# A change to a kernel

A Trainium2 kernel in Tile. Each change is traced through the code before it is run; then its result is given, and at the end why.

## The inputs

From the reference program:

~~~python
D_MODEL = 1024
BATCH = 1
SEQ = 1024
DEPTH = 1
FOX_HEADS = 8
FOX_HEAD_DIM = 64
FOX_WIDTH = FOX_HEADS * FOX_HEAD_DIM
RET_HEADS = 4
RET_HEAD_DIM = 128
RET_WIDTH = RET_HEADS * RET_HEAD_DIM
MIX_WIDTH = FOX_WIDTH + RET_WIDTH
D_FF = 4 * D_MODEL
Q_BLOCK = 128
RET_CHUNK = 128
ROPE_BASE = 10000.0
EPS = 1e-6
N_MOD = 6
IN_COLS = 4 * FOX_WIDTH + FOX_HEADS + 4 * RET_WIDTH
kernel_name = "hybrid_fox_retention_adaln_block"
_drawn_inputs = setup_inputs
def setup_inputs(seed: int = 0) -> dict:
    key = jax.random.key(seed)
    ks = jax.random.split(key, 16)
    nrm = jax.random.normal
    f32 = jnp.float32
    return {
        "x": nrm(ks[0], (BATCH, SEQ, D_MODEL), f32),
        "c": nrm(ks[1], (BATCH, D_MODEL), f32),
        "w_ada": nrm(ks[2], (DEPTH, D_MODEL, N_MOD * D_MODEL), f32) * (0.5 * D_MODEL ** -0.5),
        "b_ada": nrm(ks[3], (DEPTH, N_MOD * D_MODEL), f32) * 0.02,
        "w_in": nrm(ks[4], (DEPTH, D_MODEL, IN_COLS), f32) * D_MODEL ** -0.5,
        "b_forget": 2.0 + 0.5 * nrm(ks[5], (DEPTH, FOX_HEADS), f32),
        "q_norm_gain": 1.0 + 0.05 * nrm(ks[6], (DEPTH, FOX_HEAD_DIM), f32),
        "k_norm_gain": 1.0 + 0.05 * nrm(ks[7], (DEPTH, FOX_HEAD_DIM), f32),
        "fox_out_gain": 1.0 + 0.05 * nrm(ks[8], (DEPTH, FOX_HEADS, FOX_HEAD_DIM), f32),
        "ret_out_gain": 1.0 + 0.05 * nrm(ks[9], (DEPTH, RET_HEADS, RET_HEAD_DIM), f32),
        "w_out": nrm(ks[10], (DEPTH, MIX_WIDTH, D_MODEL), f32) * MIX_WIDTH ** -0.5,
        "w_mlp_in": nrm(ks[11], (DEPTH, D_MODEL, D_FF), f32) * D_MODEL ** -0.5,
        "w_mlp_out": nrm(ks[12], (DEPTH, D_FF, D_MODEL), f32) * D_FF ** -0.5,
    }
def setup_inputs(seed=0):
    import zlib
    import numpy as np
    out = dict(_drawn_inputs(seed))
    spreads = {}
    factors = {'b_forget': 2.821,
     'q_norm_gain': 8.0,
     'k_norm_gain': 8.0,
     'fox_out_gain': 8.0,
     'ret_out_gain': 8.0}
    for name, (base, spread) in spreads.items():
        noise = np.random.default_rng([zlib.crc32(name.encode()), seed]).standard_normal(out[name].shape)
        drawn = base * np.exp(spread * noise) if base else spread * noise
        out[name] = __import__('jax').numpy.asarray(drawn.astype(out[name].dtype))
    for name, factor in factors.items():
        out[name] = (out[name] * factor).astype(out[name].dtype)
    return out
~~~

## The kernel

This version passes the check below. Parts that the changes do not touch are left out, as marked.

~~~python
import math
from contextlib import ExitStack
import numpy as np
import concourse.bass as bass
import concourse.tile as tile
from concourse import mybir
from concourse.masks import make_identity
from concourse._compat import with_exitstack
F32 = mybir.dt.float32
F32R = mybir.dt.float32r
AF = mybir.ActivationFunctionType
ALU = mybir.AluOpType
AX = mybir.AxisListType
PSUM = bass.MemoryType.PSUM
DRAM = bass.MemoryType.DRAM
P = 128
S = 1024
D = 1024
NT = S // P
NK = D // P
FH, FD = 8, 64
RH, RD = 4, 128
FW = FH * FD
RW = RH * RD
DFF = 4 * D
EPS = 1e-6
OFF_FL = 4 * FW
OFF_R = OFF_FL + FH
CH = 512
NEG = -3.0e38
GAMMA = [1.0 - 2.0 ** (-5.0 - h) for h in range(RH)]
def _log1p_coefs(deg=10):
    k = np.arange(200)
    node = 0.5 + 0.5 * np.cos(np.pi * (k + 0.5) / 200)
    p = np.polynomial.chebyshev.Chebyshev.fit(node, np.log1p(node) / node, deg, domain=[0, 1])
    return [float(v) for v in p.convert(kind=np.polynomial.Polynomial).coef]
# ... lines 37 to 56 left out
):
    nc = tc.nc
    V, A, G, T, Q = nc.vector, nc.scalar, nc.gpsimd, nc.tensor, nc.sync
    cp = ctx.enter_context(tc.tile_pool(name="cp", bufs=1))
    wp = ctx.enter_context(tc.tile_pool(name="wp", bufs=1))
    dp = ctx.enter_context(tc.tile_pool(name="dp", bufs=1, space=DRAM))
    def tagged(tag, bufs):
        def make(shape, name, dt=F32):
            return wp.tile(shape, dt, tag=tag, name=name, bufs=bufs)
        return make
    s8 = tagged("s8", 18)
    mr = tagged("mr", 2)
# ... lines 69 to 73 left out
    def f32(ap):
        return ap.bitcast(F32)
    ident = cp.tile([P, P], F32, name="ident")
    make_identity(nc, ident)
    tri = cp.tile([P, P], F32, name="tri")
    G.memset(tri, 1.0)
    G.affine_select(out=tri, in_=tri, compare_op=ALU.is_ge, fill=0.0, base=0, pattern=[[1, P]], channel_multiplier=-1)
    sm = cp.tile([P, 210], F32, name="sm")
    used = [0]
    def cols(n):
        used[0] += n
        return sm[:, used[0] - n : used[0]]
# ... lines 86 to 94 left out
    def mod(m, k):
        return mcol[:, 8 * m + k : 8 * m + k + 1]
    rows_d = dp.tile([2, D], F32, name="rows_d")
    z_d = dp.tile([FH, S], F32, name="z_d")
    lf_d = dp.tile([FH, S], F32, name="lf_d")
    nc_d = dp.tile([FH, S], F32, name="nc_d")
    gf_d = dp.tile([S, FW], F32, name="gf_d")
    mixr_d = dp.tile([NT // 2, P, 4 * CH], F32, name="mixr_d")
    x2_d = [dp.tile([P, 2 * D], F32, name=f"x2_d{n}") for n in range(4)]
    u_d = [[dp.tile([P, 4 * CH], F32, name=f"u_d{q}{n}") for n in range(4)] for q in range(4)]
    wd_d = [[dp.tile([P, 4 * CH], F32, name=f"wd_d{q}{n}") for n in range(4)] for q in range(4)]
    def rsqrt_(ap, n):
        G.tensor_tensor(ap, ap, mhalf.to_broadcast([P, n]), op=ALU.pow)
    def split_w(raw_ap, h_ap, l_ap, eng=V):
        A.copy(h_ap, raw_ap)
        return eng.tensor_tensor(l_ap, raw_ap, f32(h_ap), op=ALU.subtract)
    px = ctx.enter_context(tc.tile_pool(name="px", bufs=1, space=PSUM))
    pT = ctx.enter_context(tc.tile_pool(name="pT", bufs=2, space=PSUM))
    pA = ctx.enter_context(tc.tile_pool(name="pA", bufs=1, space=PSUM))
    p1 = ExitStack()
    pb = p1.enter_context(tc.tile_pool(name="pb", bufs=4, space=PSUM))
    def xbank(name):
        return px.tile([P, CH], F32, tag="x", name=name)
    def bank(name):
        return pb.tile([P, CH], F32, tag="b", name=name)
    def tbank(name):
        return pT.tile([P, CH], F32, tag="T", name=name)
    def abank(name):
        return pA.tile([P, CH], F32, tag="A", name=name)
    turn = [tbank, tbank, abank]
    def rbank(name):
        turn.append(turn.pop(0))
        return turn[-1](name)
# ... lines 128 to 132 left out
    def load_ada_m(k):
        ada_m[k] = s8([P, 8, 2, P], f"wam{k}")
        for m in range(2):
            Q.dma_start(ada_m[k][:, :, m, :], wada_v[:, :, m * D + k * P : m * D + (k + 1) * P])
# ... lines 137 to 139 left out
    def load_x(g):
        xg[g] = s8([P, 2, D], f"x{g}")
        for i in range(2):
            Q.dma_start(xg[g][:, i, :], x_v[g][:, i, :])
    def load_first_w():
        wr = raw([P, 2, CH], "wr_first")
        Q.dma_start(wr, win_v[:, 0:2, OFF_R + 3 * RW : OFF_R + 4 * RW])
        early.append(wr)
# ... lines 148 to 155 left out
    V.tensor_tensor(c_act, c_act, c_sb, op=ALU.mult)
# ... lines 157 to 161 left out
    def ada_sum(w):
        for j in range(2):
            V.tensor_scalar(w[:, j], w[:, j], c_act[:, j : j + 1], None, op0=ALU.mult)
        for j in range(2, 8):
            a = w[:, j % 2]
            V.scalar_tensor_tensor(a, w[:, j], c_act[:, j : j + 1], a, op0=ALU.mult, op1=ALU.add)
    def ada_cols(w, ms, k, n):
        ps = xbank(f"mps{ms[0]}_{k}")
        for i, m in enumerate(ms):
            for j in range(n):
                T.matmul(ps[:, i : i + 1], w[:, j, i, :], ones, start=(j == 0), stop=(j == n - 1))
        for i, m in enumerate(ms):
            V.tensor_tensor(mod(m, k), ps[:, i : i + 1], bT[:, 8 * m + k : 8 * m + k + 1], op=ALU.add)
    def ada_stages(m, k, n):
        w = (mr if n > 1 else ra)([P, 8, n * P], f"wa{m}_{k}")
        def load():
            at = m * D + k * P
            tc.keep_in_program_order(A.dma_start(w, wada_v[:, :, at : at + n * P]))
        def sums():
            tc.keep_in_program_order(V.tensor_scalar(w[:, 0], w[:, 0], c_act[:, 0:1], None, op0=ALU.mult))
            for j in range(1, 8):
                V.scalar_tensor_tensor(w[:, 0], w[:, j], c_act[:, j : j + 1], w[:, 0], op0=ALU.mult, op1=ALU.add)
        def cols_():
            ps = xbank(f"mps{m}_{k}")
            for i in range(n):
                T.matmul(ps[:, i : i + 1], w[:, 0, i * P : (i + 1) * P], ones, start=True, stop=True)
            at = slice(8 * m + k, 8 * m + k + n)
            V.tensor_tensor(mcol[:, at], ps[:, 0:n], bT[:, at], op=ALU.add)
        return load, sums, cols_
    def norm_x(t):
        xt = xg[t // 2][:, t % 2, :]
        rr = r_x[:, t : t + 1]
        A.activation(ra([P, D], f"xsq{t}"), xt, AF.Square, accum_out=rr)
        V.tensor_scalar(rr, rr, 1.0 / D, EPS, op0=ALU.mult, op1=ALU.add)
        rsqrt_(rr, 1)
        V.tensor_scalar(xt, xt, rr, None, op0=ALU.mult)
    hT = {}
    def make_hT(k, half):
# ... lines 200 to 208 left out
        for dst in (h32, ht[:, 0, hs]):
            A.activation(dst, tp, AF.Identity, bias=mod(0, k), scale=mod(1, k))
        V.tensor_tensor(ht[:, 1, hs], h32, f32(ht[:, 0, hs]), op=ALU.subtract)
    def load_win(k, col, name):
        wr = raw([P, 2, CH], f"wr_{name}_{k}")
        Q.dma_start(wr, win_v[:, k : k + 2, col : col + CH])
        return wr
# ... lines 216 to 235 left out
    def proj_block(name, col, evac, hook=None):
        for half in range(2):
            proj_group(name, col, half, evac, hook)
    def copy_out(t, dst, src):
        if t % 2 == 0:
            A.copy(dst, src)
        else:
            V.tensor_copy(dst, src)
    nat = {}
    def nat_tile(name, t):
        if (name, t // 4) not in nat:
            nat[name, t // 4] = s8([P, 4, CH], f"{name}{t // 4}")
        return nat[name, t // 4][:, t % 4, :]
    fox = {}
    def fox_tile(name, n):
        if (name, n) not in fox:
            fox[name, n] = s8([P, 2, NT, P], f"{name}{n}")
        return fox[name, n]
    def fox_pair_of(name, pr):
        return fox[name, pr // 2][:, pr % 2]
# ... lines 256 to 275 left out
    def evac_rope(name):
        def go(t, ps):
# ... lines 278 to 292 left out
            G.tensor_tensor(as_, dv, cs[:, t, 64:128].unsqueeze(1).to_broadcast([P, 2 * RH, 64]), op=ALU.mult)
            V.tensor_tensor(dv[:, 0::2, :], ac[:, 0::2, :], as_[:, 1::2, :], op=ALU.subtract)
            V.tensor_tensor(dv[:, 1::2, :], as_[:, 0::2, :], ac[:, 1::2, :], op=ALU.add)
        return go
    def pinned(dst, src):
        tc.keep_in_program_order(Q.dma_start(dst, src))
    def load_gain(g):
        t = f4([P, CH], f"gain_{g.tensor.name}")
        Q.dma_start(t, g.partition_broadcast(P))
        return t
    def evac_rg(t, ps):
        d = nat_tile("gr", t)
        A.activation(d, ps, AF.Sigmoid)
        V.tensor_tensor(d, ps, d, op=ALU.mult)
        G.tensor_tensor(d, d, tabs["ret"], op=ALU.mult)
    def evac_og(t, ps):
        sg = t2([P, CH], f"sgf{t}")
        A.activation(sg, ps, AF.Sigmoid)
        G.tensor_tensor(sg, sg, tabs["fox"], op=ALU.mult)
        Q.dma_start(gf_d[t * P : (t + 1) * P, :], sg)
    def forget_logits():
# ... lines 314 to 318 left out
        V.tensor_copy(wf, wfr)
        V.tensor_tensor(wf[:, :, 32:40], wfr[:, :, 0:8], f32(wf[:, :, 0:8]), op=ALU.subtract)
        zz = s8([P, 2, S], "zz")
        z, zl = zz[:, 0, :], zz[:, 1, :]
# ... lines 323 to 331 left out
    def log_gates():
        W = S // 16
# ... lines 334 to 337 left out
        V.tensor_scalar(zz, zz, 0.0, None, op0=ALU.min)
# ... lines 339 to 344 left out
        G.tensor_tensor(p_, p_, e, op=ALU.mult)
        G.tensor_tensor(p_, zz, p_, op=ALU.subtract)
        Q.dma_start(lf_d.rearrange("h (a w) -> (h a) w", w=W), p_)
    def forget_cumsum():
        cc = s8([P, 2, S], "cc")
        Q.dma_start(cc[:FH, 0, :], lf_d)
        V.tensor_tensor_scan(
            cc[:FH, 1, :], ones[:FH, :].to_broadcast([FH, S]), cc[:FH, 0, :], 0.0, op0=ALU.mult, op1=ALU.subtract
        )
        Q.dma_start(nc_d, cc[:FH, 1, :])
    mix_ret = {}
    def retention():
        st = None
        for ch in range(NT):
# ... lines 359 to 420 left out
            A.copy(mx[:, 0, :], mp)
            V.tensor_tensor(mx[:, 1, :], mp, f32(mx[:, 0, :]), op=ALU.subtract)
            if ch % 2:
                Q.dma_start(mixr_d[ch // 2], f32(mix_ret[ch // 2].rearrange("p c m e -> p (c m e)")))
# ... lines 425 to 428 left out
    def plan(at, n, d_sum, d_col):
        m, k = cols_left[0]
        del cols_left[:n]
        stages = []
        def begin():
            stages.extend(ada_stages(m, k, n))
            stages[0]()
        todo[at].append(begin)
        todo[at + d_sum].append(lambda: stages[1]())
        todo[at + d_col].insert(0, lambda: stages[2]())
    for n in range(10):
        plan(4 * n, 2, 4, 7)
# ... lines 441 to 444 left out
    def ada_hook(k):
        for step in todo.pop(0) if todo else ():
            step()
    def ret_hook(n):
        def go(k):
            ada_hook(k)
            for _ in range(n):
                next(ret, None)
        return go
    def ahead(stage):
        def go(k):
            if k == 0:
                stage(0)
            if k + 1 < NK:
                stage(k + 1)
        return go
    def first_stage(k):
        if k + 4 < NK:
            load_ada_m(k + 4)
        if k in (4, 5):
            load_x(k - 2)
        if k == 6:
            tabs["ret"] = load_gain(ret_gain)
        ada_sum(ada_m[k])
        V.tensor_tensor(ada_m[k][:, 0], ada_m[k][:, 0], ada_m[k][:, 1], op=ALU.add)
        ada_cols(ada_m[k], [0, 1], k, 1)
        make_hT(k, 0)
# ... lines 472 to 474 left out
    for t in range(4, NT):
        norm_x(t)
    proj_group("rg", OFF_R + 3 * RW, 1, evac_rg, ahead(lambda k: make_hT(k, 1)))
    pinned(rc, rconst)
    for r in range(2):
# ... lines 480 to 491 left out
    def evac_rv(t, ps):
        copy_out(t, nat_tile("rv", t), ps)
# ... lines 494 to 501 left out
    ROWS = ((lo, hi), (hi, lo))
# ... lines 503 to 508 left out
    def prep_pair(pr):
        klt, kt, qt, wh = (s8([P, 2, S], f"{name}{pr}", dt) for name, dt in (("kl", F32R), ("kt", F32R), ("qt", F32R), ("wh", F32)))
        split = {}
        def part(name, half):
            if half:
                if name == "fk":
# ... lines 515 to 522 left out
            if name == "fk":
                A.copy(hd[:, hs], tp)
                V.tensor_tensor(rest[:, hs], tp, f32(hd[:, hs]), op=ALU.subtract)
            else:
                A.activation(hd[:, hs], tp, AF.Identity, scale=qkg)
                V.scalar_tensor_tensor(rest[:, hs], tp, qkg, f32(hd[:, hs]), op0=ALU.mult, op1=ALU.subtract)
            if half:
                return
# ... lines 531 to 539 left out
            for n in range(2):
                Q.dma_start(wh[:, n, :], nc_d[2 * pr + n, :].partition_broadcast(P))
        return (klt, kt, qt, wh), [lambda name=name, half=half: part(name, half) for name in ("fk", "fq") for half in (1, 0)]
    def first_pair(pr):
        klt, kt, qt, wh = (s8([P, 2, S], f"{name}{pr}", dt) for name, dt in (("kl", F32R), ("kt", F32R), ("qt", F32R), ("wh", F32)))
        rests = []
        for n in range(2):
            Q.dma_start(wh[:, n, :], nc_d[2 * pr + n, :].partition_broadcast(P))
        def part(name, half):
            tp = rbank(f"{name}p{pr}{half}")
            for i in range(4):
                T.transpose(tp[:, i * P : (i + 1) * P], fox_pair_of(name, pr)[:, half * 4 + i, :], ident)
            hs = slice(half * CH, (half + 1) * CH)
            if name == "fk":
                for n, (own, _) in enumerate(ROWS):
                    A.copy(kt[own, n, hs], tp[own, :])
                for n, (own, _) in enumerate(ROWS):
                    V.tensor_tensor(klt[own, n, hs], tp[own, :], f32(kt[own, n, hs]), op=ALU.subtract)
            else:
                if half:
# ... lines 560 to 562 left out
                for n, (own, _) in enumerate(ROWS):
                    V.scalar_tensor_tensor(
                        rests[0][own, hs], tp[own, :], qkg[own, :], f32(qt[own, n, hs]), op0=ALU.mult, op1=ALU.subtract
                    )
            if half:
                return
            for n, (own, oth) in enumerate(ROWS):
# ... lines 570 to 572 left out
                else:
                    Q.dma_start(f32(qt[oth, n, :]), f32(rests[0][own, :]))
        return (klt, kt, qt, wh), [lambda name=name, half=half: part(name, half) for name in ("fk", "fq") for half in (1, 0)]
    for _ in ret:
        pass
    parts = []
    def prep_hook(k):
        nonlocal ops
        ada_hook(k)
        if k == 0:
            ops, made = first_pair(0)
            parts.extend(made)
        elif k % 2 == 0:
            parts.pop(0)()
# ... lines 587 to 590 left out
    for n, m in enumerate((2, 5)):
# ... lines 592 to 595 left out
        Q.dma_start(rows_d[n, :].rearrange("(k p) -> k p", p=P), gs)
    for part in parts:
        part()
    p1.close()
    p2 = ExitStack()
    pS = p2.enter_context(tc.tile_pool(name="pS", bufs=2, space=PSUM))
    pV = p2.enter_context(tc.tile_pool(name="pV", bufs=2, space=PSUM))
    turn2 = [tbank, lambda name: pV.tile([P, CH], F32, tag="V", name=name)]
    def score_units(pr, i, ops, den, ps):
        klt, kt, qt, wh = ops
        W = (i + 1) * P
        dg = slice(i * P, W)
        mcs = [(nm2[n][:, i : i + 1], ma2[n][:, i % 4 : i % 4 + 1]) for n in range(2)]
        def unit(c0):
# ... lines 610 to 615 left out
            sp = [pS.tile([P, CH], F32, tag="S", name=f"S{pr}{n}{i}{c0}")[:, : c_.stop - c0] for n in range(2)]
# ... lines 617 to 629 left out
            def exps():
                for n in range(2):
                    A.activation(
                        ps[n][:, :W], ps[n][:, :W], AF.Exp, bias=mcs[n][0], scale=-1.0,
                        accum_out=den[:, 2 * i + n : 2 * i + n + 1],
                    )
            return exps
        return [lambda c0=c0: unit(c0) for c0 in range(0, W, CH)]
    def value_unit(pr, gg, ps, av, j2):
        js = (j2, j2 + 1)
        pts = {}
        def turned():
            for j in js:
                i0 = max(j - 2 * gg, 0)
                tp = turn2[j2 // 2 % 2](f"pt{pr}{gg}{j}").rearrange("p (n q) -> p n q", n=2)
                for n in range(2):
                    for i in range(i0, 2):
                        T.transpose(tp[:, n, i * P : (i + 1) * P], ps[i][n][:, j * P : (j + 1) * P], ident)
                pts[j] = r2([P, 2, 2 * P], f"pT{pr}{gg}{j}")
                (V.tensor_copy if j % 2 else A.copy)(pts[j][:, :, i0 * P :], tp[:, :, i0 * P :])
        def times():
            for j in js:
                i0 = max(j - 2 * gg, 0)
                at = slice(gg % 2 * 2 * P + i0 * P, (gg % 2 + 1) * 2 * P)
                for n, (own, _) in enumerate(ROWS):
                    T.matmul(
                        av[own, at],
                        fox_pair_of("fv", pr)[:, j, n * FD : (n + 1) * FD],
                        pts[j][:, n, i0 * P :],
                        start=(j == 0),
                        stop=(j == 2 * gg + 1),
                    )
        return turned, times
    def load_gate(pr):
        gt2[pr] = (raw if pr < 3 else ra)([P, NT, P], f"gt{pr}")
        Q.dma_start(gt2[pr], gf_d[:, pr * P : (pr + 1) * P].rearrange("(t p) d -> p t d", p=P))
    def finish_half(pr, g, av, den):
        gt = gt2[pr][:, 4 * g : 4 * g + 4, :]
        at = t2([P, CH], f"avT{pr}{g}")
# ... lines 669 to 673 left out
        V.scalar_tensor_tensor(dn, dn, EPS, dn, op0=ALU.mult, op1=ALU.mult)
        box = []
        def rows():
            nb = xbank(f"nb{pr}{g}")
            for i in range(4):
                T.transpose(nb[:, i * P : (i + 1) * P], at[:, i * P : (i + 1) * P], ident)
            box.append(nb)
            A.activation(o, nb, AF.Square)
            V.tensor_reduce(rr, ov, axis=AX.X, op=ALU.add)
            V.scalar_tensor_tensor(rr, rr, 1.0 / FD, dn, op0=ALU.mult, op1=ALU.add)
            rsqrt_(rr, 8)
        def norm():
            V.tensor_tensor(
                ov, box[0].rearrange("p (a d) -> p a d", d=FD), rr.unsqueeze(2).to_broadcast([P, 8, FD]), op=ALU.mult
            )
            G.tensor_tensor(o, o, gt.rearrange("p t d -> p (t d)"), op=ALU.mult)
        def turned():
            if mix_fox[pr] is None:
                mix_fox[pr] = s8([P, 2, S], f"mixf{pr}", F32R)
            mx = mix_fox[pr]
            tp = xbank(f"mtp{pr}{g}")
            for i in range(4):
                T.transpose(tp[:, i * P : (i + 1) * P], o[:, i * P : (i + 1) * P], ident)
            hs = slice(g * CH, (g + 1) * CH)
            A.copy(mx[:, 0, hs], tp)
            V.tensor_tensor(mx[:, 1, hs], tp, f32(mx[:, 0, hs]), op=ALU.subtract)
        return [rows, norm, None, turned]
    def reload_ret(g, make):
        mix_ret[g] = make([P, 2, 2, CH], f"mixr_{g}", F32R)
        Q.dma_start(f32(mix_ret[g].rearrange("p c m e -> p (c m e)")), mixr_d[g])
# ... lines 704 to 718 left out
    def first_scores(k):
        if k in (1, 2, 4, 5):
            exps = first.pop(0)()
            if exps:
                exps()
    proj_group("fv", 2 * FW, 1, evac_fox("fv"), first_scores, banks=[xbank, tbank, tbank, abank])
    LAG = 3
    x2, later = [], []
    ready, done = {(0, 3): 0}, set()
    p_of, av_of = {(0, 3): ps0}, {}
    steps = [(pr, gg) for pr in range(4) for gg in (3, 2, 1, 0)]
    ahead_s, ahead_v = steps[1:], list(steps)
    scores, values, waiting = [], [], None
    rnd = 0
# ... lines 733 to 749 left out
    def open_values(pr, gg):
        if gg % 2:
            av_of[pr, gg // 2] = abank(f"av{pr}{gg // 2}")
        return [(pr, gg, value_unit(pr, gg, p_of[pr, gg], av_of[pr, gg // 2], 2 * u), u == gg) for u in range(gg + 1)]
    nxt = exps = None
    ENG = mybir.EngineType
    load_gate(0)
    with tc.manual_schedule(engines={ENG.PE, ENG.Activation, ENG.DVE, ENG.Pool}):
        while ahead_s or scores or ahead_v or values or waiting or exps:
            if not values and ahead_v and ready.get(ahead_v[0], 1 << 30) <= rnd:
# ... lines 760 to 786 left out
            rnd += 1
    last = [p for p in later if p]
    reload_ret(2, mr)
    reload_ret(3, mr)
    p2.close()
    p3 = ExitStack()
    pb3 = p3.enter_context(tc.tile_pool(name="pb3", bufs=4, space=PSUM))
    turn3 = [lambda name: pb3.tile([P, CH], F32, tag="b3", name=name)] * 4 + [abank, xbank]
    def bank3(name):
        turn3.append(turn3.pop(0))
        return turn3[-1](name)
    gm = f4([P, D], "gm")
    Q.dma_start(gm, rows_d[0, :].partition_broadcast(P))
    wout_v = w_out.rearrange("(k p) e -> p k e", p=P)
    def x2_tok(t):
        return x2[t // 2][:, t % 2, :]
    def out_group(name, rows, nk, hf, toks, lhs, gate, hook=None):
        ps = {}
        wr = None
        cs_ = slice(hf * CH, (hf + 1) * CH)
        for kk in range(nk):
            if hook:
                hook(kk)
            if kk % 2 == 0:
                wr = raw([P, 2, CH], f"wr_{name}_{kk}")
                Q.dma_start(wr, rows(kk, cs_))
            w = wr[:, kk % 2, :]
            ws = f4([P, 2, CH], f"ws_{name}_{kk}", F32R)
            split_w(w, ws[:, 0, :], ws[:, 1, :])
            for n, t in enumerate(toks):
                if kk == 0:
                    ps[t] = bank3(f"po_{name}_{t}")
                lh, ll = lhs(kk, t)
                T.matmul(ps[t], lh, ws[:, 0, :], start=(kk == 0), stop=False)
                T.matmul(ps[t], lh, ws[:, 1, :], start=False, stop=False)
                T.matmul(ps[t], ll, ws[:, 0, :], start=False, stop=(kk == nk - 1))
        for t in toks:
            xs = x2_tok(t)[:, cs_]
            tmp = t2([P, CH], f"ga{name}{t}")
            V.tensor_tensor(tmp, ps[t], gate[:, cs_], op=ALU.mult)
            G.tensor_tensor(xs, tmp, xs, op=ALU.add)
    def mix_lhs(kk, t):
        if kk < 4:
            m = mix_ret[t // 2][:, t % 2]
            return m[:, 0, kk * P : (kk + 1) * P], m[:, 1, kk * P : (kk + 1) * P]
        m = mix_fox[kk - 4]
        return m[:, 0, t * P : (t + 1) * P], m[:, 1, t * P : (t + 1) * P]
    def wout_rows(kk, cs_):
        k = (kk + 4) % 8
        return wout_v[:, k : k + 2, cs_]
    h2r, h2 = {}, {}
    def h2_norm(t):
        xt = x2_tok(t)
        rr = r_x[:, t : t + 1]
        A.activation(ra([P, D], f"x2sq{t}"), xt, AF.Square, accum_out=rr)
        V.tensor_scalar(rr, rr, 1.0 / D, EPS, op0=ALU.mult, op1=ALU.add)
        rsqrt_(rr, 1)
        xn = [r2([P, CH], f"xn{t}{n}") for n in range(2)] if t < 5 else None
        if xn is None:
            v = s8([P, D], f"xn{t}")
            V.tensor_scalar(v, xt, rr, None, op0=ALU.mult)
            xn = [v[:, n * CH : (n + 1) * CH] for n in range(2)]
        else:
            for n in range(2):
                V.tensor_scalar(xn[n], xt[:, n * CH : (n + 1) * CH], rr, None, op0=ALU.mult)
        Q.dma_start(x2_d[t // 2][:, t % 2 * D : (t % 2 + 1) * D], xt)
        return xn
    def h2_turn(t, xn):
        half, cs_ = t // 4, slice(t % 4 * P, (t % 4 + 1) * P)
        for kq in range(2):
            tp = tbank(f"h2p{t}{kq}")
            for k in range(4):
                T.transpose(tp[:, k * P : (k + 1) * P], xn[kq][:, k * P : (k + 1) * P], ident)
            for k in range(4):
                dst, src_ = raw_of(f"r{half + 1}{kq + 1}")[:, k, cs_], tp[:, k * P : (k + 1) * P]
                sc, sh = mod(4, 4 * kq + k), mod(3, 4 * kq + k)
                if kq == 0:
                    A.activation(dst, src_, AF.Identity, bias=sh, scale=sc)
                else:
                    V.tensor_scalar(dst, src_, sc, sh, op0=ALU.mult, op1=ALU.add)
    def split_part(name, r, cs_):
        v = h2r[r][:, :, cs_]
        hh, hl = (part_of(name, part)[:, :, cs_] for part in range(2))
        A.copy(hh, v)
        V.tensor_tensor(hl, v, f32(hh), op=ALU.subtract)
    def make_h2(t):
        h2_turn(t, h2_norm(t))
        if t < 4:
            for kq in range(2):
                split_part(f"A1{kq + 1}", f"r1{kq + 1}", slice(t * P, (t + 1) * P))
        else:
            make_s2(t)
    def make_s2(t):
        cs_ = slice(t % 4 * P, (t % 4 + 1) * P)
        r21, r22, r11 = (h2r[r][:, :, cs_] for r in ("r21", "r22", "r11"))
        V.tensor_tensor(r21, r22, r21, op=ALU.add)
        V.tensor_tensor(r11, r21, r11, op=ALU.subtract)
        split_part("S2", "r11", cs_)
    def raw_of(name):
        if name not in h2r:
            h2r[name] = s8([P, 4, CH], f"h2{name}")
        return h2r[name]
    def part_of(name, part):
        if (name, part) not in h2:
            h2[name, part] = s8([P, 4, CH], f"h2{name}{part}", F32R)
        return h2[name, part]
    allt = list(range(NT))
    LO, HI = allt[:5], allt[5:]
    def finish_hook(kk):
        if last:
            last.pop(0)()
    def h2_hook(kk):
        if kk < 5:
            make_h2(kk)
    out_group("woA0", wout_rows, NK, 0, LO, mix_lhs, gm, finish_hook)
    out_group("woA1", wout_rows, NK, 1, LO, mix_lhs, gm)
    out_group("woB0", wout_rows, NK, 0, HI, mix_lhs, gm, h2_hook)
    out_group("woB1", wout_rows, NK, 1, HI, mix_lhs, gm)
    upper = [xbank, abank, tbank, tbank]
    lower = [lambda name: pb3.tile([P, CH], F32, tag="b3", name=name)] * 4
    wup_v = w_up.rearrange("(k p) e -> p k e", p=P)
    wdn_v = w_down.rearrange("(k p) e -> p k e", p=P)
    NE = 8
    W2 = 2 * P
    stores, rest22 = [], []
    def pieces(w):
        return w if isinstance(w, list) else [w]
    def minus(dst, u, v):
        if any(isinstance(w, list) for w in (dst, u, v)):
            dst, u, v = (w if isinstance(w, list) else [w[:, 0:2], w[:, 2:4]] for w in (dst, u, v))
        for a, b, c_ in zip(pieces(dst), pieces(u), pieces(v)):
            V.tensor_tensor(a, b, c_, op=ALU.subtract)
    class Eighth:
        def __init__(self, e):
            self.e = e
            self.make = (lower if e % 2 == 0 else upper)
            self.b, self.split, self.c12 = {}, {}, None
        def load(self, names):
            for name, make in (("11", raw), ("21", f4), ("12", f4), ("22", f4)):
                if name in names:
                    r, c_ = int(name[0]) - 1, int(name[1]) - 1
                    if self.e == 1 and name == "22":
                        w = self.halves(name)
                    else:
                        w = make([P, 4, W2], f"wu{self.e}_{name}")
                    self.b[name] = w
                    at = self.e * CH + c_ * W2
                    n = 4 // len(pieces(w))
                    for i, v in enumerate(pieces(w)):
                        Q.dma_start(v, wup_v[:, 4 * r + n * i : 4 * r + n * i + n, at : at + W2])
        def halves(self, name):
            return [r2([P, 2, W2], f"wu{self.e}_{name}{i}") for i in range(2)]
        def halve(self, name):
            s = self.split[name] = mr([P, 2, 4, W2], f"wu{self.e}s{name}", F32R)
            w = pieces(self.b[name])
            n = 4 // len(w)
            for i, v in enumerate(w):
                r = split_w(v, s[:, 0, n * i : n * i + n], s[:, 1, n * i : n * i + n])
            if name == "22" and self.e > 1:
                rest22[:] = [r]
        def product(self, left, name, banks, first):
            if name not in self.split:
                self.halve(name)
            s = self.split.pop(name)
            for f in range(2):
                for k in range(4):
                    for m, (pw, ph) in enumerate(((0, 0), (0, 1), (1, 0))):
                        T.matmul(
                            banks[f],
                            s[:, pw, k, f * P : (f + 1) * P],
                            h2[left, ph][:, k, :],
                            start=(first and k == 0 and m == 0),
                            stop=(k == 3 and m == 2),
                            skip_group_check=not first,
                        )
        def square(self, st, f):
            if self.e < 2 and st is not self.c12:
                A.activation(st[:, f], st[:, f], AF.Relu)
                A.activation(st[:, f], st[:, f], AF.Square)
            else:
                V.scalar_tensor_tensor(st[:, f], st[:, f], 0.0, st[:, f], op0=ALU.max, op1=ALU.mult)
        def put(self, n, st):
            at = self.e % 2 * 2 * CH
            stores.append(lambda: Q.dma_start(u_d[self.e // 2][n][:, at : at + 2 * CH], st.rearrange("p f c -> p (f c)")))
        def one(self):
            self.X = [self.make[f](f"X{self.e}_{f}") for f in range(2)]
            self.product("A11", "11", self.X, True)
            self.ua = s8([P, 2, 2, CH], f"ua{self.e}")
            self.c11, self.c22 = self.ua[:, 0], self.ua[:, 1]
            for f in range(2):
                A.copy(self.c11[:, f], self.X[f])
        def two(self):
            Y = [self.make[2 + f](f"Y{self.e}_{f}") for f in range(2)]
            self.product("A12", "21", Y, True)
            self.Y = Y
            if self.e > 1:
                self.tees()
                self.end_two()
        def end_two(self):
            for f in range(2):
                V.tensor_tensor(self.c11[:, f], self.Y[f], self.c11[:, f], op=ALU.add)
                self.square(self.c11, f)
            self.put(0, self.c11)
        def tees(self):
            b = self.b
            V.tensor_tensor(b["12"], b["12"], b["11"], op=ALU.subtract)
            b["2"] = self.halves("2") if self.e == 1 else ra([P, 4, W2], f"wt{self.e}")
            if rest22:
                with tc.issue_after(rest22[0].ins):
                    minus(b["2"], b["22"], b["12"])
            else:
                minus(b["2"], b["22"], b["12"])
        def six(self):
            self.product("S2", "2", self.X, False)
            self.ub = s8([P, 2, 2, CH], f"ub{self.e}")
            self.c12, self.c21 = self.ub[:, 0], self.ub[:, 1]
            for f in range(2):
                A.copy(self.c12[:, f], self.X[f])
            if self.e > 1:
                self.more_tees()
        def more_tees(self):
            b = self.b
            minus(b["11"], b["2"], b["11"])
            minus(b["21"], b["21"], b["2"])
        def five(self):
            self.Z = [self.make[2 + f](f"Z{self.e}_{f}") for f in range(2)]
            self.product("S1", "12", self.Z, True)
            for f in range(2):
                A.copy(self.c22[:, f], self.Z[f])
        def seven(self):
            self.product("S3", "11", self.X, False)
            for f in range(2):
                V.tensor_tensor(self.c22[:, f], self.X[f], self.c22[:, f], op=ALU.add)
                self.square(self.c22, f)
            self.put(3, self.c22)
        def three(self):
            self.product("S4", "22", self.Z, False)
            for f in range(2):
                V.tensor_tensor(self.c12[:, f], self.Z[f], self.c12[:, f], op=ALU.add)
                self.square(self.c12, f)
            self.put(1, self.c12)
        def four(self):
            self.product("A22", "21", self.X, False)
            for f in range(2):
                A.activation(self.c21[:, f], self.X[f], AF.Relu)
                V.scalar_tensor_tensor(self.c21[:, f], self.X[f], 0.0, self.c21[:, f], op0=ALU.max, op1=ALU.mult)
                V.tensor_tensor(self.c21[:, f], self.c21[:, f], self.c22[:, f], op=ALU.add)
            self.put(2, self.c21)
    gf, wg = [], []
    def gate_load(n):
        if not gf:
            for hf in range(2):
                gf.append(t2([P, CH], f"gf{hf}"))
                Q.dma_start(gf[hf], rows_d[1, hf * CH : (hf + 1) * CH].partition_broadcast(P))
            t = s8([P, 2, 2, CH], "wg")
            wg.extend([t[:, i, hf] for hf in range(2)] for i in range(2))
            wg.extend([r2([P, CH], f"wg{i}{hf}") for hf in range(2)] for i in range(2))
        for hf in range(2):
            Q.dma_start(wg[n % 4][hf], wdn_v[:, n, hf * CH : (hf + 1) * CH])
    def gate_times(n):
        w = wg[n % 4]
        for hf in range(2):
            G.tensor_tensor(w[hf], w[hf], gf[hf], op=ALU.mult)
        if n % 4 < 2:
            G.tensor_tensor(w[1], w[1], w[0], op=ALU.subtract)
    def gate_store(n):
        e, c_, f = n // 4, n // 2 % 2, n % 2
        at = (e % 2 * 2 + f) * CH
        for hf in range(2):
            Q.dma_start(wd_d[e // 2][2 * c_ + hf][:, at : at + CH], wg[n % 4][hf])
    eighths = [Eighth(e) for e in range(NE)]
    e0, e1 = eighths[:2]
    whole = slice(0, CH)
    steps = [lambda e=e, n=n: getattr(eighths[e], n)() for n in ("six", "five", "seven", "three", "four") for e in range(2)]
    for e in range(2, NE):
        steps += [lambda e=e, n=n: getattr(eighths[e], n)() for n in ("one", "two", "six", "five", "seven", "three", "four")]
    side = [[] for _ in range(len(steps) + 4)]
    for n in range(32):
        at = 12 + n
        for d, what in ((0, gate_load), (1, gate_times), (2, gate_store)):
            side[at + d].append(lambda what=what, n=n: what(n))
    for e in range(2, NE):
        at = 4 if e == 2 else 10 + 7 * (e - 3)
        side[at].append(lambda e=e: eighths[e].load(("11", "21", "12")))
        at = 7 if e == 2 else 10 + 7 * (e - 3) + 4
        side[at].append(lambda e=e: eighths[e].load(("22",)))
    e0.load(("11", "21"))
    e0.halve("11")
    e0.halve("21")
    e1.load(("11", "21"))
    xn = {t: h2_norm(t) for t in HI}
    ENG = mybir.EngineType
    for e in (e0, e1):
        e.load(("12", "22"))
    with tc.manual_schedule(engines={ENG.PE, ENG.Activation, ENG.DVE}):
        e0.one()
        h2_turn(HI[0], xn[HI[0]])
        make_s2(HI[0])
        e0.tees()
        e1.halve("11")
        e0.two()
        h2_turn(HI[1], xn[HI[1]])
        make_s2(HI[1])
        e1.halve("21")
        e1.one()
        h2_turn(HI[2], xn[HI[2]])
        make_s2(HI[2])
        e1.two()
        e0.halve("2")
        e1.tees()
        split_part("S1", "r21", whole)
        e1.halve("2")
        e0.end_two()
        e0.more_tees()
        e1.end_two()
        e1.more_tees()
        split_part("A22", "r22", whole)
        r22, r12, r11 = (h2r[r] for r in ("r22", "r12", "r11"))
        V.tensor_tensor(r22, r22, r11, op=ALU.subtract)
        split_part("S3", "r22", whole)
        V.tensor_tensor(r12, r12, r11, op=ALU.subtract)
        split_part("S4", "r12", whole)
    with tc.manual_schedule(engines={ENG.SP}):
        for n, step in enumerate(steps):
            due = list(stores)
            stores.clear()
            step()
            for what in side[n] + due:
                what()
        for what in sum(side[len(steps) :], []) + stores:
            what()
    x2b = []
    for q in range(4):
        blk = {}
        def load(name):
            d, n = {"a11": (u_d, 0), "a12": (u_d, 1), "s1": (u_d, 2), "a22": (u_d, 3),
                    "b11": (wd_d, 0), "t1": (wd_d, 1), "b21": (wd_d, 2), "b22": (wd_d, 3)}[name]
            blk[name] = s8([P, 4, CH], f"{name}_{q}")
            Q.dma_start(blk[name].rearrange("p f c -> p (f c)"), d[q][n])
        def add(banks, half, hf, end=False):
            cs_ = slice(hf * CH, (hf + 1) * CH)
            for i in range(4):
                t = 4 * half + i
                xs = x2b[t // 2][:, t % 2, cs_]
                V.tensor_tensor(xs, banks[i], xs, op=ALU.add)
                if end and q == 3:
                    Q.dma_start(out[t * P : (t + 1) * P, cs_], xs)
        def product(n, av, bv, banks, first, odd):
            sa = [s8([P, 4, CH], f"sa{q}{n}{part}", F32R) for part in range(2)]
            split_w(av, sa[0], sa[1])
            if odd:
                sb = [[f4([P, 2, CH], f"sb{q}{n}{part}{g}", F32R) for g in range(2)] for part in range(2)]
                for g in range(2):
                    split_w(bv(g), sb[0][g], sb[1][g])
            else:
                sb = [mr([P, 4, CH], f"sb{q}{n}{part}", F32R) for part in range(2)]
                for g in range(2):
                    gg_ = slice(2 * g, 2 * g + 2)
                    split_w(bv(g), sb[0][:, gg_], sb[1][:, gg_])
                sb = [[s[:, 0:2], s[:, 2:4]] for s in sb]
            for i in range(4):
                ii = slice(i * P, (i + 1) * P)
                for a in range(4):
                    for m, (pa, pb_) in enumerate(((0, 0), (0, 1), (1, 0))):
                        T.matmul(
                            banks[i],
                            sa[pa][:, a, ii],
                            sb[pb_][a // 2][:, a % 2, :],
                            start=(first and a == 0 and m == 0),
                            stop=(a == 3 and m == 2),
                            skip_group_check=not first,
                        )
        def two(name):
            return lambda g: blk[name][:, 2 * g : 2 * g + 2]
        for name in ("a11", "b11", "t1", "b22", "a12", "b21"):
            load(name)
        def load_x2(n):
            x2b.append(s8([P, 2, D], f"x2b{n}"))
            Q.dma_start(x2b[n].rearrange("p i d -> p (i d)"), x2_d[n])
        t_two = [raw([P, 2, CH], f"wdt{q}{g}") for g in range(2)]
        for g in range(2):
            G.tensor_tensor(t_two[g], two("b22")(g), two("t1")(g), op=ALU.subtract)
        X = [lower[i](f"V{q}_{i}") for i in range(4)]
        product(1, blk["a11"], two("b11"), X, True, 0)
        if q == 0:
            load_x2(0)
            load_x2(1)
        load("s1")
        add(X, 0, 0)
        V.tensor_tensor(blk["a11"], blk["s1"], blk["a11"], op=ALU.subtract)
        Y = [upper[i](f"W{q}_{i}") for i in range(4)]
        product(2, blk["a12"], two("b21"), Y, True, 1)
        add(Y, 0, 0, True)
        for g in range(2):
            G.tensor_tensor(two("b11")(g), t_two[g], two("b11")(g), op=ALU.subtract)
            G.tensor_tensor(two("b21")(g), two("b21")(g), t_two[g], op=ALU.subtract)
        load("a22")
        if q == 0:
            load_x2(2)
            load_x2(3)
        product(6, blk["a11"], lambda g: t_two[g], X, False, 0)
        add(X, 0, 1)
        V.tensor_tensor(blk["a12"], blk["a12"], blk["a11"], op=ALU.subtract)
        Y = [upper[i](f"U{q}_{i}") for i in range(4)]
        product(5, blk["s1"], two("t1"), Y, True, 1)
        add(Y, 1, 1)
        V.tensor_tensor(blk["s1"], blk["a22"], blk["a11"], op=ALU.subtract)
        product(7, blk["s1"], two("b11"), X, False, 0)
        add(X, 1, 1, True)
        product(3, blk["a12"], two("b22"), Y, False, 1)
        add(Y, 0, 1, True)
        product(4, blk["a22"], two("b21"), X, False, 0)
        add(X, 1, 0, True)
    p3.close()
_INS = [
    "x", "c", "w_ada", "b_ada", "w_in", "b_forget", "q_norm_gain", "k_norm_gain",
    "fox_out_gain", "ret_out_gain", "w_out", "w_mlp_in", "w_mlp_out",
]
def _shape_constants():
    pos = np.arange(S, dtype=np.float32)
    inv = np.power(np.float32(10000.0), -np.arange(0, RD, 2, dtype=np.float32) / np.float32(RD)).astype(np.float32)
    ang = (pos[:, None] * inv[None, :]).astype(np.float32).astype(np.float64)
    rope = np.concatenate([np.cos(ang), np.sin(ang)], axis=1).astype(np.float32)
    n = np.arange(P, dtype=np.float64)[:, None]
    gam = np.array(GAMMA)[None, :]
    rconst = np.concatenate([RD**-0.5 * gam ** -(n + 1.0), EPS * gam ** (-2.0 * (n + 1.0)), gam**P + 0 * n], axis=1).astype(np.float32)
    return rope, rconst
def kernel(**inputs):
    import concourse.bacc as _bacc
    import concourse.tile as _tile
    from concourse.bass_utils import run_bass_kernel_spmd as _run
    nc = _bacc.Bacc("TRN2", target_bir_lowering=False, num_devices=1)
    arrays, args = {}, []
    def add(name, a):
        a = np.ascontiguousarray(a)
        arrays[f"in_{name}_dram"] = a
        args.append(nc.dram_tensor(f"in_{name}_dram", a.shape, mybir.dt.from_np(a.dtype), kind="ExternalInput").ap())
    for name in _INS:
        a = np.asarray(inputs[name])[0]
        if name in ("fox_out_gain", "ret_out_gain"):
            a = a.reshape(-1)
        add(name, a)
    rope, rconst = _shape_constants()
    add("rope", rope)
    add("rconst", rconst)
    args.append(nc.dram_tensor("out_0_dram", (S, D), F32, kind="ExternalOutput").ap())
    with _tile.TileContext(nc, schedule_with_timeline_sim=True) as tc:
        tile_block(tc, *args)
    r = _run(nc, [arrays], core_ids=[0])
    return r.results[0]["out_0_dram"].reshape(1, S, D)
~~~

## The check

Each version is built for the chip and then run in the instruction-level simulator with its race detector on. The run must end, and the outputs must be finite and agree with the reference within bounds. A version can fail by a data race, a semaphore race, a deadlock, NaN or inf, wrong values, a read of memory that it has not written, or a refusal by the build. The simulator fills memory that was never written with NaN and refuses most reads of bytes that still belong to an earlier tile. Tile gives a tile its slot at its first write; tiles of one tag take their slots in the order in which the code first writes them, while other ready work may be reordered; a deadlock over slots is found when the kernel is built.

## Change 1, to the kernel above

~~~diff
--- before.py
+++ after.py
@@ -984,7 +984,7 @@
                 self.end_two()
         def end_two(self):
             for f in range(2):
-                V.tensor_tensor(self.c11[:, f], self.Y[f], self.c11[:, f], op=ALU.add)
+                self.last = V.tensor_tensor(self.c11[:, f], self.Y[f], self.c11[:, f], op=ALU.add)
                 self.square(self.c11, f)
             self.put(0, self.c11)
         def tees(self):
@@ -1082,12 +1082,12 @@
         e0.one()
         h2_turn(HI[0], xn[HI[0]])
         make_s2(HI[0])
-        e0.tees()
         e1.halve("11")
         e0.two()
         h2_turn(HI[1], xn[HI[1]])
         make_s2(HI[1])
         e1.halve("21")
+        e0.tees()
         e1.one()
         h2_turn(HI[2], xn[HI[2]])
         make_s2(HI[2])
@@ -1097,15 +1097,19 @@
         split_part("S1", "r21", whole)
         e1.halve("2")
         e0.end_two()
+        e1.end_two()
+    for name in ("A22", "S3", "S4"):
+        for part in range(2):
+            part_of(name, part)
+    r21, r22, r12, r11 = (h2r[r] for r in ("r21", "r22", "r12", "r11"))
+    V.tensor_tensor(r21, r22, r11, op=ALU.subtract)
+    with tc.issue_after(e1.last.ins):
         e0.more_tees()
-        e1.end_two()
         e1.more_tees()
-        split_part("A22", "r22", whole)
-        r22, r12, r11 = (h2r[r] for r in ("r22", "r12", "r11"))
-        V.tensor_tensor(r22, r22, r11, op=ALU.subtract)
-        split_part("S3", "r22", whole)
-        V.tensor_tensor(r12, r12, r11, op=ALU.subtract)
-        split_part("S4", "r12", whole)
+    split_part("S3", "r21", whole)
+    V.tensor_tensor(r12, r12, r11, op=ALU.subtract)
+    split_part("S4", "r12", whole)
+    split_part("A22", "r22", whole)
     with tc.manual_schedule(engines={ENG.SP}):
         for n, step in enumerate(steps):
             due = list(stores)
~~~

### Trace

1. The diff, hunk by hunk.
 - `end_two`: stores the instruction of the `c11` add in `self.last`; no operand changes.
 - `e0.tees()` moves from before `e1.halve("11")` to after `e1.halve("21")`, still before `e1.one()`.
 - `e0.more_tees()` leaves the manual block, and `e1.end_two()` closes that block.
 - `part_of` is called for A22, S3 and S4, two parts each: six `s8` tiles are named before their first writes.
 - `r22 - r11` now goes into `r21` instead of `r22`.
 - `more_tees` of both eighths runs under `tc.issue_after(e1.last.ins)`, outside `manual_schedule`.
 - `split_part("S3", ...)` reads `r21`; S4 is unchanged in operands; A22 is split last from `r22`.

2. Values held by the raw tiles. `make_s2` runs for tokens 5, 6, 7 in the block and for token 4 in `make_h2`: `r21 = r22 + r21`, then `r11 = r21 - r11`, then S2 from `r11`. So r21 holds S1 and r11 holds S2. Before: S3 raw is r22 - S2, written in `r22` after A22 was split. After: `r21 = r22 - r11`, the same value in another tile. Does anything still need r21 as S1? `split_part("S1", "r21", whole)` comes earlier in program order inside the block; its two reads (`A.copy` on Activation, the subtract on DVE) precede the new write. Tile tracks the write after read across engines. r21 is not read again except by the S3 split. Values agree.

3. A22 from `r22`: after the change nothing overwrites `r22`, since its former overwrite is gone. `split_part("A22","r22",whole)` gives the true A22. S4: `r12 - r11`, where r12 is A12-raw from `h2r`. `product("A12", ...)` uses the parts `h2["A12", ph]`, made earlier from `r12`. Nothing changes there.

4. `e0.tees()` moved. It computes `b["12"] -= b["11"]`, then `b["2"] = ra(...)`, then `b["2"] = b["22"] - b["12"]`. Its readers are `e0.halve("2")`, after `e1.two()`, and later steps. Do the jumped calls touch those buffers? `e1.halve("11")` allocates `mr` and reads e1's `b["11"]` (raw); `e0.two()` pops the split "21" and runs PE into Y. `h2_turn(HI[1])` writes raw_of r21, r22. `make_s2` uses h2r. `e1.halve("21")` allocates mr and reads e1's b21. None reads e0's `b["12"]` or `b["2"]`. Does it depend on `e0.halve("12")`? That one is done lazily in `five`, after the block, in both versions.

5. Tag order of `ra`: `b["2"]` for e0 is `ra`; e1's `b["2"]` is made of halves in `r2`. Other `ra` writers in between: `x2sq{t}` for HI come from `h2_norm`, before the block. Inside the jumped stretch there is no `ra`. The tile keeps its place in the `ra` sequence. `rest22` is empty for e < 2, because only `e > 1` fills it, so the plain `minus` runs.

6. `mr` ring of 2. Order of first writes: e0s11, e0s21, e1s11, e1s21, e0s2, e1s2, then `five` and later. e0s11 is freed by `e0.one()`, and e1s11 waits for that; e0s21 is freed by `e0.two()`, and e1s21 needs it. In the DVE and Activation queue: `e1.halve("21")` waits for PE of `e0.two()`, which needs Y banks (`lower[2..3]`) and A12 parts, all earlier. The moved `tees` sits behind that wait in DVE order. Does PE in `e0.two()` need tees? No. Does `e1.one()` need it? No. So no cycle arises: `e0.halve("2")` follows both placements.

7. Dropping of `more_tees` out of the block: `b["11"] = b["2"] - b["11"]`, `b["21"] = b["21"] - b["2"]`. For e1, `b["2"]` is a list of halves, which `minus` cuts into pairs. The reads of the old b11 and b21 (`halve`, `tees`) precede in program order. Readers of the new values are `seven` (halve "11") and `four` (halve "21"), in `steps`, still after. `b["2"]` of e0 was read by `e0.halve("2")`, before. Every access is tracked.

8. Which slot does each new first write need? The six `s8` tiles are A22a, A22b, S3a, S3b, S4a, S4b. `part_of` calls tile() only; by the stated rule a slot goes at first write. First writes are now in the order S3, S4, A22, where before they were A22, S3, S4. The tag `s8` has 18 slots of 8 KiB. Count of live `s8` tiles near there: raw r21, r22, r11, r12 (4); parts A11, A12, S2, S1 (8), making 12; A22, S3, S4 (6), making 18. `xn5..7` are `s8([P, D])` (4 KiB in 8 KiB slots), and x2 tiles also occupy slots. Then `ua0`, `ua1` are `s8([P,2,2,CH])` too, first written in `one()`: 20 in all. So slots must come free: `r21`, `r22`, `r11`, `r12` release after their last reads.

9. Run the ring. Live in the old version once the block nears its end: 4 raw, A11 (2), A12 (2), S2 (2), S1 (2), ua0, ua1 = 14; A22 pair = 16; S3 pair = 18; then raw r22 is released (after the S3 split). S4 pair takes a slot from r22's release and one more: r11 releases after `r12 - r11`. So at S4: 18 live minus r22 minus r11 = 16, plus 2 = 18. Then r12 releases. `ub0` (step six) gets r12's slot; `ub1` needs another: A11 and A12 are needed only by `one`/`two` of later eighths, so they stay live to the end. After S4: A11, A12, S2, S1, A22, S3, S4 = 14, ua0, ua1 = 16, ub0, ub1 = 18; r21 released after S1. Correction to the count above: r21 was released after the S1 split, so old live before A22 is 13, A22 15, S3 17, minus r22, r11, S4 fits.

10. New version: before S3, live are r21, r22, r11, r12 (4), 8 parts, ua0, ua1 = 14. S3 pair = 16. r21 is released after the S3 split. `r12 - r11` releases r11: 14. S4 pair = 16, r12 released: 15. A22 pair = 17, r22 released: 16. ub0, ub1 = 18. The peak stays at or below 18, so the slots suffice. The xn and x2 tiles leave by their `h2_turn` reads and DMA stores, earlier in both versions.

11. Does slot order matter for the early `part_of` calls? Were a slot order tied to naming (A22 before S3), A22's writes would wait for slots only: 14 + 2 = 16 for A22, + 2 = 18 for S3, then r21, r22, r11 go. Even that order has room. The dictionary `h2` makes each tile once, so `split_part` reuses it.

12. `issue_after(e1.last.ins)`: `e1.last` is the f=1 add of `end_two`, on DVE. `more_tees` is DVE only, so NoSync edges run forward from a traced instruction. `end_two` has run for e1 by then; `V.tensor_tensor` returns an object with `.ins`, as `rest22[0].ins` uses the same return from `split_w`. The `last` list in the outer scope is a separate name. The add depends on Y of `e1.two()`, earlier. For e > 1, `self.last` is written and unused.

13. Could freed scheduling break the order on queues? The `V` and `A` work outside manual blocks may be reordered by readiness: `steps` run with only SP manual. `six` for e0 uses X banks with `first=False`, start False: it accumulates on X of `one`, whose tile is tracked; the `A.copy` to c12 follows. DVE work before it does not touch PSUM X. The `mr` tile for `five` (e0s12) needs e0s2 released by `six`, which needs only S2 and the split made in the block. `seven` needs S3, `three` S4, `four` A22: all traced before those steps. `product` waits on data by tracked dependencies, with no backward edge; the raw ring's stored loads for e=2 (`load` at side[4]) wait on e0's b11 release after `seven`, unchanged.

14. The riskiest new access is the write of `r22 - r11` into `r21`, closed by `split_part("S1", "r21", whole)` preceding it in program order. The second risk is the new order of `s8` first writes, which the count of 18 slots admits, although S2's and x2's exact releases sit partly on the builder's scheduling. The forecast is that the outputs match and the build finds no cycle.

Verdict before the run: it passes the check (chance of passing: 82 in 100).

### Result

The version passed the check.

## Why change 1 passed

A near version deadlocked:

~~~text
DeadlockException: Deadlock detected!
Tile h2A221_6540 (needed by I-6631, InstTensorTensor from kernel.py::871) is waiting for a slot of tag 's8' of pool 'wp' (bufs=18); all of that tag's slots are held by h2A110_5922, h2A111_5923, h2A120_5926, h2A121_5927, h2A220_6539, h2S10_6530, h2S11_6531, h2S20_6109, h2S21_6110, h2S30_6541, h2S31_6542, h2S40_6543, h2S41_6544, h2r22_6102, ua0_6363, ua1_6471, ub0_6581, ub1_6611.
Tile wu2s11_6903 (needed by I-6904, InstTensorCopy from kernel.py::109) is waiting for a slot of tag 'mr' of pool 'wp' (bufs=2); all of that tag's slots are held by wu0s21_6833, wu1s21_6867.
[cut]
~~~

From that version to this one:

~~~diff
--- before.py
+++ after.py
@@ -985,5 +985,5 @@
         def end_two(self):
             for f in range(2):
-                V.tensor_tensor(self.c11[:, f], self.Y[f], self.c11[:, f], op=ALU.add)
+                self.last = V.tensor_tensor(self.c11[:, f], self.Y[f], self.c11[:, f], op=ALU.add)
                 self.square(self.c11, f)
             self.put(0, self.c11)
@@ -1058,6 +1058,5 @@
     e0, e1 = eighths[:2]
     whole = slice(0, CH)
-    steps = [lambda: None] * 2
-    steps += [lambda e=e, n=n: getattr(eighths[e], n)() for n in ("five", "seven", "three", "four") for e in range(2)]
+    steps = [lambda e=e, n=n: getattr(eighths[e], n)() for n in ("six", "five", "seven", "three", "four") for e in range(2)]
     for e in range(2, NE):
         steps += [lambda e=e, n=n: getattr(eighths[e], n)() for n in ("one", "two", "six", "five", "seven", "three", "four")]
@@ -1098,18 +1097,15 @@
         split_part("S1", "r21", whole)
         e1.halve("2")
-        for name in ("A22", "S3", "S4"):
-            for part in range(2):
-                part_of(name, part)
         e0.end_two()
         e1.end_two()
-        e0.six()
-        e0.halve("12")
-        e1.six()
-        e1.halve("12")
+    for name in ("A22", "S3", "S4"):
+        for part in range(2):
+            part_of(name, part)
     r21, r22, r12, r11 = (h2r[r] for r in ("r21", "r22", "r12", "r11"))
     V.tensor_tensor(r21, r22, r11, op=ALU.subtract)
-    e0.more_tees()
+    with tc.issue_after(e1.last.ins):
+        e0.more_tees()
+        e1.more_tees()
     split_part("S3", "r21", whole)
-    e1.more_tees()
     V.tensor_tensor(r12, r12, r11, op=ALU.subtract)
     split_part("S4", "r12", whole)
~~~

The tightest place is tag `s8`, 18 slots. Before the S3 split the live tiles are r21, r22, r11, r12, eight parts of A11, A12, S1 and S2, and ua0 and ua1: 14. S3 makes 16, and r21 then goes. `r12 - r11` frees r11. S4 returns the count to 16, and r12 goes: 15. A22 makes 17, r22 goes, and `ub0` and `ub1` then bring it to 18.

What keeps this right is that "six" is back in `steps`, so `self.ub = s8(...)` is first written after `split_part("A22", "r22", whole)`. The rule, from the check's text, is that a slot is given at first write and that one tag's first writes follow code order.

The near version ran `e0.six()` and `e1.six()` inside the manual block. Its message lists exactly this: thirteen parts, r22, ua0, ua1, ub0 and ub1 hold all 18, while h2A221 waits. r22 cannot go until the subtract that writes h2A221 has read it, and ub0 and ub1 wait for later steps, of which `four` needs A22. The `mr` line of the message is likely downstream of this.

The values hold because `split_part("S1", "r21", whole)` reads r21 before `r22 - r11` overwrites it, and Tile orders the write after those reads.

On a chip. No chip run of this version is shown, and a pass in the simulator leaves that open.

The trace in hindsight. The forecast was right. Step 10 decided it: its count, 17 at A22 and 18 with ub0 and ub1, recomputes exactly, and the near version's list of holders agrees with it. Step 7 has false words: "`b["2"]` is a list of halves, which `minus` cuts into pairs". That list is already two pieces; `minus` cuts the whole tiles `b["11"]` and `b["21"]`. The first count of step 9 kept r21 live too long, and the step corrected it to 13, 15 and 17. The pass settles step 14's doubt about releases. Step 13's claim about the load for e=2 rests on the depth of the raw ring, which is left out. The `issue_after` edges of step 12 also caused no cycle.

To carry over. When a change moves a step or a split whose tiles share one tag, recount the live slots in the order of first writes, and check that the long-lived tiles first written before a split still leave it the slots that it must fill before its last read frees one.
